# A change to a kernel

A Trainium2 kernel in Tile. Each change is traced through the code before it is run; then its result is given, and at the end why.

## The inputs

From the reference program:

~~~python
D_MODEL = 1024
BATCH = 1
SEQ = 2048
DEPTH = 2
N_MIXERS = 2
N_ATTN_LAYERS = (DEPTH + 1) // 2
N_POOL_LAYERS = DEPTH // 2
N_HEADS = 16
QK_NOPE_DIM = 64
QK_ROPE_DIM = 32
V_HEAD_DIM = 64
Q_LORA_RANK = 256
KV_LORA_RANK = 128
ROPE_THETA = 10000.0
Q_BLOCK = 128
POOL_WINDOWS = (2, 4, 8, 16)
N_POOL_GROUPS = 4
POOL_GROUP_DIM = D_MODEL // N_POOL_GROUPS
N_EXPERT_GROUPS = 8
EXPERTS_PER_GROUP = 8
N_EXPERTS = N_EXPERT_GROUPS * EXPERTS_PER_GROUP
TOP_K_IN_GROUP = 2
D_EXPERT = 256
EXPERT_BLOCK = 128
DEEPNORM_ALPHA = (2 * DEPTH) ** 0.25
DEEPNORM_BETA = (8 * DEPTH) ** -0.25
LN_EPS = 1e-5
RMS_EPS = 1e-6
kernel_name = 'mla_pool_hier_moe_deepnorm'
_drawn_inputs = setup_inputs
def setup_inputs(seed: int = 0) -> dict:
    key = jax.random.key(seed)
    ks = jax.random.split(key, 24)
    f32 = jnp.float32
    nrm = lambda k, shape, s: jax.random.normal(k, shape, f32) * s
    LAT = Q_LORA_RANK + KV_LORA_RANK + QK_ROPE_DIM
    return {
        'x': jax.random.normal(ks[0], (BATCH, SEQ, D_MODEL), f32),
        'positions': (jnp.arange(SEQ, dtype=jnp.int32)[None, :]
                      + jax.random.randint(ks[1], (BATCH, 1), 0, 4096, dtype=jnp.int32)),
        'ln_g': 1.0 + nrm(ks[2], (DEPTH, 2, D_MODEL), 0.02),
        'ln_b': nrm(ks[3], (DEPTH, 2, D_MODEL), 0.02),
        'mla_w_in': nrm(ks[4], (N_ATTN_LAYERS, D_MODEL, LAT), D_MODEL ** -0.5),
        'mla_q_norm': 1.0 + nrm(ks[5], (N_ATTN_LAYERS, Q_LORA_RANK), 0.02),
        'mla_w_uq': nrm(ks[6], (N_ATTN_LAYERS, Q_LORA_RANK, N_HEADS * (QK_NOPE_DIM + QK_ROPE_DIM)), Q_LORA_RANK ** -0.5),
        'mla_kv_norm': 1.0 + nrm(ks[7], (N_ATTN_LAYERS, KV_LORA_RANK), 0.02),
        'mla_w_ukv': nrm(ks[8], (N_ATTN_LAYERS, KV_LORA_RANK, N_HEADS * (QK_NOPE_DIM + V_HEAD_DIM)), KV_LORA_RANK ** -0.5),
        'mla_w_o': nrm(ks[9], (N_ATTN_LAYERS, N_HEADS * V_HEAD_DIM, D_MODEL), (N_HEADS * V_HEAD_DIM) ** -0.5 * DEEPNORM_BETA),
        'pool_w': nrm(ks[10], (N_POOL_LAYERS, N_POOL_GROUPS, POOL_GROUP_DIM, POOL_GROUP_DIM), POOL_GROUP_DIM ** -0.5 * DEEPNORM_BETA),
        'pool_b': nrm(ks[11], (N_POOL_LAYERS, D_MODEL), 0.02),
        'pool_scale': 1.0 + nrm(ks[12], (N_POOL_LAYERS, D_MODEL), 0.1),
        'moe_w_grp': nrm(ks[13], (DEPTH, D_MODEL, N_EXPERT_GROUPS), D_MODEL ** -0.5),
        'moe_b_grp': nrm(ks[14], (DEPTH, N_EXPERT_GROUPS), 0.01),
        'moe_w_exp': nrm(ks[15], (DEPTH, D_MODEL, N_EXPERTS), D_MODEL ** -0.5),
        'moe_b_exp': nrm(ks[16], (DEPTH, N_EXPERTS), 0.01),
        'moe_w1': nrm(ks[17], (DEPTH, N_EXPERTS, D_MODEL, D_EXPERT), D_MODEL ** -0.5),
        'moe_w3': nrm(ks[18], (DEPTH, N_EXPERTS, D_MODEL, D_EXPERT), D_MODEL ** -0.5),
        'moe_w2': nrm(ks[19], (DEPTH, N_EXPERTS, D_EXPERT, D_MODEL), D_EXPERT ** -0.5 * DEEPNORM_BETA),
    }
def setup_inputs(seed=0):
    import zlib
    import numpy as np
    out = dict(_drawn_inputs(seed))
    spreads = {}
    factors = {'mla_q_norm': 8.0,
     'mla_kv_norm': 8.0,
     'pool_b': 3.723,
     'moe_b_grp': 7.327,
     'moe_b_exp': 26.989}
    for name, (base, spread) in spreads.items():
        noise = np.random.default_rng([zlib.crc32(name.encode()), seed]).standard_normal(out[name].shape)
        drawn = base * np.exp(spread * noise) if base else spread * noise
        out[name] = __import__('jax').numpy.asarray(drawn.astype(out[name].dtype))
    for name, factor in factors.items():
        out[name] = (out[name] * factor).astype(out[name].dtype)
    return out
~~~

## The kernel

This version passes the check below. Parts that the changes do not touch are left out, as marked.

~~~python
import math
from contextlib import ExitStack
import numpy as np
import concourse.bass as bass
import concourse.tile as tile
from concourse import mybir
F32 = mybir.dt.float32
F32R = mybir.dt.float32r
BF16 = mybir.dt.bfloat16
I32 = mybir.dt.int32
U32 = mybir.dt.uint32
AF = mybir.ActivationFunctionType
ALU = mybir.AluOpType
AX = mybir.AxisListType
PSUM = bass.MemoryType.PSUM
DRAM = bass.MemoryType.DRAM
P = 128
S = 2048
D = 1024
NT = S // P
ND = D // P
NE = 64
# ... lines 23 to 28 stand in the diff
NBIG = 3
BIG_AT = 22
TABLE_AT = (20, 28, 36)
NBUF = 4
FAR = 8192
NWO = 5
LATE = -4
# ... lines 36 to 42 stand in the diff
NF = F // P
EMPTY = 1.0e6
H = 16
DN = 64
DR = 32
# ... lines 48 to 50 left out
LAT = QL + KL + DR
DQ = DN + DR
TB = 512
NB = S // TB
SCALE = DQ ** -0.5
RMS_EPS = 1e-6
LN_EPS = 1e-5
# ... lines 58 to 63 stand in the diff
    nc = tc.nc
    c = Consts()
    c.ident = pool.tile([P, P], F32, name="ident")
    nc.gpsimd.memset(c.ident, 1.0)
    nc.gpsimd.affine_select(c.ident, c.ident, pattern=[[-1, P]], compare_op=ALU.is_equal, fill=0.0,
                            base=0, channel_multiplier=1)
    c.ones = pool.tile([P, P], F32, name="ones")
    nc.gpsimd.memset(c.ones, 1.0)
    c.onesb = pool.tile([P, P], BF16, name="onesb")
    nc.gpsimd.memset(c.onesb, 1.0)
    c.trib = pool.tile([P, P], BF16, name="trib")
    nc.gpsimd.affine_select(c.trib, c.onesb, pattern=[[1, P]], compare_op=ALU.is_gt, fill=0.0,
                            base=0, channel_multiplier=-1)
# ... lines 77 to 88 stand in the diff
                            base=-HP, channel_multiplier=1)
    nc.gpsimd.affine_select(c.swap[:, HP:], c.ones[0:SL - HP, HP:], pattern=[[-1, HP]], compare_op=ALU.is_equal, fill=0.0,
                            base=0, channel_multiplier=1)
    c.iotai = pool.tile([P, P], I32, name="iotai")
    nc.gpsimd.iota(c.iotai, pattern=[[1, P]], base=0, channel_multiplier=0)
# ... lines 94 to 96 left out
    nc.gpsimd.iota(c.toki, pattern=[[P, NT]], base=1, channel_multiplier=1)
    c.tok1 = pool.tile([P, NT], F32, name="tok1")
    nc.vector.tensor_copy(c.tok1, c.toki)
    c.half = pool.tile([P, 2], F32, name="half")
    nc.vector.tensor_scalar(c.half[:, 0:1], c.tok1[:, 0:1], HP + 0.5, None, op0=ALU.is_lt)
    nc.vector.tensor_scalar(c.half[:, 1:2], c.tok1[:, 0:1], HP + 0.5, None, op0=ALU.is_gt)
    c.row = pool.tile([P, 1], F32, name="row")
    nc.vector.tensor_scalar(c.row, c.half[:, 1:2], float(-HP), -1.0, op0=ALU.mult, op1=ALU.add)
    nc.vector.tensor_tensor(c.row, c.row, c.tok1[:, 0:1], op=ALU.add)
    return c
def run_slots(starts):
    starts = {k: list(v) for k, v in starts.items()}
    active = []
    slot = min(starts)
# ... lines 111 to 121 left out
def split(nc, hi, lo, src, lo_engine=None):
    nc.scalar.copy(hi, src)
    (lo_engine or nc.vector).tensor_tensor(lo, src, hi.bitcast(F32), op=ALU.subtract)
# ... lines 125 to 139 left out
def rope_tables(tc, pool, w, positions, freq, cs):
# ... lines 141 to 146 left out
    def stages():
# ... lines 148 to 178 left out
        for j in range(P // DR):
            rows = slice(j * DR, (j + 1) * DR)
# ... lines 181 to 184 left out
def projections(tc, c, I, QN, QR, K, KR, V, CS, after):
    nc = tc.nc
    with ExitStack() as ctx, ExitStack() as ctxa:
        pa = ctxa.enter_context(tc.tile_pool(name="pj0", bufs=2, reuse_waits="tile"))
        psa = ctxa.enter_context(tc.tile_pool(name="pj_ps0", bufs=2, space=PSUM, reuse_waits="tile"))
        p1 = ctx.enter_context(tc.tile_pool(name="pj1", bufs=1, side="right", reuse_waits="tile"))
        p2 = ctx.enter_context(tc.tile_pool(name="pj2", bufs=2, side="right", reuse_waits="tile"))
        ps = ctx.enter_context(tc.tile_pool(name="pj_ps", bufs=2, side="right", space=PSUM, reuse_waits="tile"))
        xr = {}
        def load_x(t):
            xr[t] = pa.tile([P, ND, 256], F32, name="xr")
            for j in range(2 if t == 0 else 1):
                sl = slice(j * P, (j + 1) * P) if t == 0 else slice(0, 256)
# ... lines 198 to 201 left out
        def wsplit(wt, ap, lo_engine=None, width=1024):
            rows = max(1, width // wt[0].shape[2])
# ... lines 204 to 220 left out
        def latents(t):
# ... lines 222 to 224 left out
            yield from wait_stages(4)
# ... lines 226 to 228 left out
            for h in range(2):
                hs = slice(4 * h, 4 * h + 4)
# ... lines 231 to 248 left out
            ln = pa.tile([P, LAT], F32, name="ln")
# ... lines 250 to 272 left out
            pt = ps.tile([P, TB], F32, name="pt", bufs=4)
# ... lines 274 to 318 left out
                pv = ps.tile([P, TB], F32, name="pt", bufs=4)
# ... lines 320 to 347 left out
        base = 4 + 4 * 3 + 17
# ... lines 349 to 362 left out
class Router:
    def __init__(self, tc, c, pool, work, psum, psum1, w_grp, b_grp, w_exp, b_exp, tag):
        nc = tc.nc
        self.tc, self.nc, self.c = tc, nc, c
        self.work, self.psum = work, psum
        self.wr = pool.tile([P, ND, NG + NE], F32, name="wr")
        nc.sync.dma_start(self.wr[:, :, 0:NG], w_grp.rearrange("(k p) g -> p k g", p=P))
        nc.sync.dma_start(self.wr[:, :, NG:], w_exp.rearrange("(k p) g -> p k g", p=P))
        self.br = pool.tile([P, NG + NE], F32, name="br")
        nc.scalar.dma_start(self.br[:, 0:NG], b_grp.partition_broadcast(P))
        nc.scalar.dma_start(self.br[:, NG:], b_exp.partition_broadcast(P))
        self.ohsum = pool.tile([P, NE], BF16, name=f"ohsum{tag}")
        nc.gpsimd.memset(self.ohsum, 0.0)
        self.exp_ = pool.tile([P, NT, 2], F32, name=f"rexp{tag}")
        self.pos = pool.tile([P, NT, 2], F32, name=f"rpos{tag}")
        self.val = pool.tile([P, NT, 2, 2], F32, name=f"rval{tag}")
        for k in range(2):
            nc.gpsimd.tensor_scalar(self.val[:, :, k, 0], c.tok1, 1.0, float(k * S), op0=ALU.mult, op1=ALU.add)
        self.ptab = psum1.tile([P, P], F32, name="ptab")
        self.perm = pool.tile([P, 2, NE], F32, name=f"perm{tag}")
        self.order = pool.tile([1, NE], I32, name=f"order{tag}")
        self.big = pool.tile([P, NBIG], F32, name=f"big{tag}")
        self.arranged = False
    def tile(self, t, xT):
# ... lines 387 to 419 left out
        nc.vector.tensor_scalar(g8, gf, float(NJ), None, op0=ALU.mult)
# ... lines 421 to 426 left out
        ps = w.tile([P, 1], F32, name="ps", bufs=4)
        nc.scalar.activation(pe, em[:, 0:2], AF.Exp, bias=nem, accum_out=ps)
        den = w.tile([P, 1], F32, name="den", bufs=4)
        nc.vector.tensor_tensor(den, ps, gs, op=ALU.mult)
# ... lines 431 to 460 left out
    def arrange(self, twice):
# ... lines 462 to 469 left out
        above = w.tile([P, 2, NE], F32, name="ov", bufs=2)[:, 0]
        nc.vector.tensor_scalar(above, every, mine, None, op0=ALU.is_gt)
        rank = w.tile([P, 1], F32, name="erank", bufs=1)
        nc.vector.tensor_reduce(rank, above, axis=AX.X, op=ALU.add)
        late = w.tile([P, 1], F32, name="late", bufs=1)
        nc.vector.tensor_scalar(late, rank, NP - 0.5, None, op0=ALU.is_gt)
        col = w.tile([P, 1], F32, name="ecol", bufs=1)
        nc.vector.tensor_scalar(col, rank, -2.0, float(NE + NP - 1), op0=ALU.mult, op1=ALU.add)
        nc.vector.scalar_tensor_tensor(col, col, late, rank, op0=ALU.mult, op1=ALU.add)
        for v in range(2):
            nc.vector.tensor_scalar(self.perm[:, v, :], c.iota[:, 0:NE], col, c.half[:, v:v + 1], op0=ALU.is_equal, op1=ALU.mult)
# ... lines 481 to 484 left out
        nc.vector.tensor_copy(self.order, po[0:1, 0:NE])
        nc.vector.tensor_copy(self.big, po[:, 0:NBIG])
        self.arranged = True
    def finish(self, pool, tag):
        nc, c, w = self.nc, self.c, self.work
        val = w.tile([P, 2, NP], F32, name="fval", bufs=1)
        nc.gpsimd.memset(val, 0.0)
        flat = w.tile([P, P], F32, name="ohp", bufs=2)
        nc.vector.tensor_copy(flat, self.ptab)
        pt = self.psum.tile([P, 2, NE], F32, name="plog")
        nc.tensor.matmul(pt, flat, self.perm.rearrange("p v e -> p (v e)"), start=True, stop=True)
# ... lines 496 to 517 stand in the diff
        nc.vector.tensor_copy(v, val)
        val = v
    em = w.tile([P, n], F32, name="sre", bufs=1)
    nc.vector.tensor_scalar(em, val, 0.5, EMPTY, op0=ALU.is_lt, op1=ALU.mult)
    d = w.tile([P, n], F32, name="srd", bufs=1)
    nc.vector.scalar_tensor_tensor(d, val, -1.0, em, op0=ALU.add, op1=ALU.add)
    hi = w.tile([P, n], F32, name="srh", bufs=1)
    nc.vector.tensor_scalar(hi, d, S - 0.5, float(-S), op0=ALU.is_gt, op1=ALU.mult)
    isrc = pool.tile([P, n], I32, name=f"isrc{tag}")
    nc.vector.tensor_tensor(isrc, d, hi, op=ALU.add)
    idst = pool.tile([P, n], I32, name=f"idst{tag}")
    nc.vector.tensor_copy(idst, d)
    return isrc, idst
class Attention:
    def __init__(self, tc, c, QN, QR, K, KR, V, M, R, OT):
        self.tc, self.nc, self.c = tc, tc.nc, c
        self.QN, self.QR, self.K, self.KR, self.V, self.M, self.R, self.OT = QN, QR, K, KR, V, M, R, OT
        self.kt, self.vs, self.qs, self.live = {}, {}, {}, {}
        self.ready, self.loaded = set(), set()
        self.order = [(hp, b) for hp in range(H // 2) for b in range(NB)]
        self.ctx = ExitStack()
        self.maxima_of_all = self.all_maxima()
    def pool(self, name, bufs, **kw):
        return self.ctx.enter_context(self.tc.tile_pool(name=name, bufs=bufs, reuse_waits="tile", **kw))
    def begin(self):
# ... lines 543 to 548 left out
        nc.gpsimd.affine_select(self.maskb, self.maskb, pattern=[[-1, P]], compare_op=ALU.is_ge, fill=-1.0e30,
                                base=0, channel_multiplier=1)
        self.maskt = p0.tile([P, P], F32, name="maskt")
        nc.gpsimd.memset(self.maskt, 0.0)
        nc.gpsimd.affine_select(self.maskt, self.maskt, pattern=[[1, P]], compare_op=ALU.is_ge, fill=-1.0e30,
                                base=0, channel_multiplier=-1)
# ... lines 555 to 591 left out
    def maxima(self, hp, b):
# ... lines 593 to 615 left out
        pt = self.psm.tile([P, TB], F32, name="pm", bufs=2)
# ... lines 617 to 629 left out
    def finish(self, hp, b, po, acc):
# ... lines 631 to 662 left out
        queue = nc.scalar if (hp, b) == self.order[-1] else nc.sync
# ... lines 664 to 682 left out
    def apply(self, hp, b, k, pe, c0):
# ... lines 684 to 687 left out
        last = k == 4 * b + 3
# ... lines 689 to 696 left out
    def run(self, wo):
# ... lines 698 to 702 left out
        self.ps = self.pool("at_ps", 2, space=PSUM)
# ... lines 704 to 726 left out
        while pending:
            g = self.apply(*pending.pop(0))
            if g:
                active.append(g)
# ... lines 731 to 733 left out
        self.ctx.close()
def normalize(nc, w, z, total):
    nm = w.tile([P, 1], F32, name="lnnm", bufs=4)
    if total.shape[1] == 2:
        nc.vector.tensor_scalar(nm, total[:, 0:1], total[:, 1:2], -1.0 / D, op0=ALU.add, op1=ALU.mult)
    else:
        nc.vector.tensor_scalar(nm, total, -1.0 / D, None, op0=ALU.mult)
    yield
    sq = w.tile([P, D], BF16, name="lnsq", bufs=1)
# ... lines 743 to 745 left out
    nc.vector.tensor_scalar(rs, rs, 1.0 / D, LN_EPS, op0=ALU.mult, op1=ALU.add)
    rsqrt(nc, w, rs)
    nb = w.tile([P, 1], F32, name="lnnb", bufs=4)
    nc.vector.tensor_tensor(nb, nm, rs, op=ALU.mult)
# ... lines 750 to 761 stand in the diff
        nc = self.nc
        yield from normalize(nc, self.work, z, total)
        yield
        nc.gpsimd.tensor_tensor(z, z, self.g, op=ALU.mult)
        yield
        nc.vector.tensor_tensor(dst, z, self.b, op=ALU.add)
def transposed(nc, c, ps, work, x, out):
    xT = work.tile([P, ND, P], F32, name="rxT")
    out.append(xT)
    for half in range(2):
        pt = ps.tile([P, 4, P], F32, name="rpt", bufs=2)
        for j in range(4):
            k = half * 4 + j
            nc.tensor.transpose(pt[:, j, :], x[:, k * P:(k + 1) * P], c.ident)
        yield
        nc.scalar.copy(xT[:, half * 4:half * 4 + 4, :], pt)
class OutWeights:
    def __init__(self, tc, I, pool):
        self.nc, self.w_o = tc.nc, I["w_o"]
        self.parts = [self.pair(pool, k) for k in range(NWO)]
    @staticmethod
    def pair(pool, k):
        return [pool.tile([P, D], F32R, name=f"wo{s}{k}") for s in "HL"]
    def fill(self, k, raw):
        self.nc.sync.dma_start(raw, self.w_o[k * P:(k + 1) * P, :])
        split(self.nc, *self.parts[k], raw)
def output_projection(tc, c, I, wo, OT, X1, rt_pool, prefetch):
    nc = tc.nc
    with ExitStack() as ctx:
        p1 = ctx.enter_context(tc.tile_pool(name="op1", bufs=1, reuse_waits="tile"))
        ps = ctx.enter_context(tc.tile_pool(name="op_ps", bufs=2, space=PSUM, reuse_waits="tile"))
        ps1 = ctx.enter_context(tc.tile_pool(name="op_ps1", bufs=1, space=PSUM, reuse_waits="tile"))
        w = ctx.enter_context(tc.tile_pool(name="op2", bufs=2, reuse_waits="tile"))
        for k in range(NWO, ND):
            wo.parts.append(wo.pair(p1, k))
            wo.fill(k, w.tile([P, D], F32, name="z", bufs=4))
# ... lines 798 to 800 left out
        def token_tile(t):
            sl = slice(t * P, (t + 1) * P)
# ... lines 803 to 809 left out
            for half in range(2):
                pz = ps.tile([P, 512], F32, name="pz", bufs=3)
                hs = slice(half * 512, half * 512 + 512)
# ... lines 813 to 823 left out
            xT = []
            yield from transposed(nc, c, ps1, w, z, xT)
            yield
            yield from rt.tile(t, lambda k: xT[0][:, k, :])
# ... lines 828 to 832 left out
def residual(nc, w, X, Y, sl, out, loads, x=None):
    t0 = sl.start
    ya = w.tile([P, D], F32, name="rya", bufs=6)
    nc.sync.dma_start(ya, Y[sl, :])
    yb = w.tile([P, D], F32, name="ryb")
    loads.append(nc.sync.dma_start(yb, Y[t0 + S:t0 + S + P, :]))
    if x is None:
        x = w.tile([P, D], F32, name="rx")
        nc.sync.dma_start(x, X[sl, :])
    yield
    nc.gpsimd.tensor_tensor(ya, ya, yb, op=ALU.add)
    yield
    total = w.tile([P, 1], F32, name="rtotal", bufs=4)
    nc.vector.scalar_tensor_tensor(ya, x, ALPHA, ya, op0=ALU.mult, op1=ALU.add, accum_out=total)
    out += [ya, total]
class PoolMixer:
    def __init__(self, tc, c, I, pool):
        self.tc, self.c, self.I = tc, c, I
        self.band = [pool.tile([P, 4, P], F32, name=f"band{i}") for i in range(3)]
        self.pw = pool.tile([P, 4, 2, F], F32, name="pw")
        self.ag = pool.tile([P, D], F32, name="ag")
        self.gcol = pool.tile([P, ND], F32, name="gcol")
        self.cpair = pool.tile([P, D], F32R, name="cpair")
        self.csel = pool.tile([P, P], F32R, name="csel")
    def build(self, row, square):
        nc, c, I = self.tc.nc, self.c, self.I
        pw, ag, gcol, cpair = self.pw, self.ag, self.gcol, self.cpair
# ... lines 860 to 866 stand in the diff
            nc.gpsimd.affine_select(same, c.ones, pattern=[[1, P]], compare_op=ALU.is_ge, fill=0.0,
                                    base=0, channel_multiplier=-1)
            nc.gpsimd.affine_select(same, same, pattern=[[-1, P]], compare_op=ALU.is_gt, fill=0.0,
                                    base=win, channel_multiplier=1)
            cnt = square()
            nc.vector.tensor_scalar(cnt, c.iota, 1.0, float(win), op0=ALU.add, op1=ALU.min)
            nc.vector.reciprocal(cnt, cnt)
            nc.vector.tensor_tensor(first, same, cnt, op=ALU.mult)
            nc.vector.tensor_tensor(first, first, c.ident, op=ALU.subtract)
            nc.vector.scalar_tensor_tensor(same, same, 1.0 / win, c.ident, op0=ALU.mult, op1=ALU.subtract)
            nc.gpsimd.memset(before, 1.0 / win)
            nc.gpsimd.affine_select(before, before, pattern=[[-1, P]], compare_op=ALU.is_gt, fill=0.0,
                                    base=win - P, channel_multiplier=1)
        yield
        psc = row()
        nc.scalar.dma_start(psc, I["pool_scale"].partition_broadcast(P))
# ... lines 883 to 888 stand in the diff
                                               pw[:, g, k, :], op0=ALU.mult, op1=ALU.mult)
        yield
        nc.vector.tensor_tensor(const, const, psc, op=ALU.mult)
        lb = row()
        nc.scalar.dma_start(lb, I["ln_b"][0, 1].partition_broadcast(P))
        nc.vector.scalar_tensor_tensor(const, lb, ALPHA, const, op0=ALU.mult, op1=ALU.add)
        nc.scalar.copy(cpair, const)
        nc.vector.tensor_tensor(cpair[HP:], const[HP:], cpair[HP:].bitcast(F32), op=ALU.subtract)
        one = square()
        nc.vector.tensor_tensor(one[:, 0:1], c.ident[:, 0:1], c.ident[:, HP:HP + 1], op=ALU.add)
        nc.vector.tensor_copy(self.csel, one[:, 0:1].broadcast_to([P, P]))
def pool_layer(tc, c, I, mixer, X1, Y, X3, rt_pool, prefetch):
    nc = tc.nc
    with ExitStack() as ctx:
        p1 = ctx.enter_context(tc.tile_pool(name="pl1", bufs=1, reuse_waits="tile"))
        ps = ctx.enter_context(tc.tile_pool(name="pl_ps", bufs=2, space=PSUM, reuse_waits="tile"))
        ps1 = ctx.enter_context(tc.tile_pool(name="pl_ps1", bufs=1, space=PSUM, reuse_waits="tile"))
        w = ctx.enter_context(tc.tile_pool(name="pl2", bufs=2, reuse_waits="tile"))
        band, pw, ag, cpair, csel = mixer.band, mixer.pw, mixer.ag, mixer.cpair, mixer.csel
        x2s, loads = {}, []
        n2 = rt = None
        def token_tile(t):
            sl = slice(t * P, (t + 1) * P)
# ... lines 912 to 920 left out
            for half in range(2):
                pt = ps1.tile([P, 4, P], F32, name="rpt", bufs=2)
# ... lines 923 to 933 left out
            for half in range(2):
                hs = slice(half * 512, half * 512 + 512)
# ... lines 936 to 948 left out
            xT = []
            yield from transposed(nc, c, ps1, w, x3, xT)
            yield
            yield from rt.tile(t, lambda k: xT[0][:, k, :])
# ... lines 953 to 964 left out
class Moe:
    def __init__(self, tc, c, X, Y, w1, w3, w2, wpool, tag):
        self.tc, self.nc, self.c = tc, tc.nc, c
        self.X, self.Y = X, Y
        self.w1, self.w3, self.w2 = w1, w3, w2
        self.wpool, self.tag = wpool, tag
        self.w, self.scat, self.last = {}, [], {}
        pairs = list(range(NBIG, NBIG + BIG_AT)) + list(range(NBIG)) + list(range(NBIG + BIG_AT, NP))
        self.jobs = [(kind, p) for p in pairs for kind in ("xab" if p < NBIG else "ab")]
        self.experts = [p + NP * side for p in pairs for side in range(2)]
    def load(self, number, pool=None):
        nc = self.nc
        e = nc.values_load(number, engines=[mybir.EngineType.SP], min_val=0, max_val=NE - 1,
                           skip_runtime_bounds_check_because="a number of an expert, or 0 past the list's end")
        pool = pool or self.wpool
        w13 = pool.tile([P, ND, 2, F], F32, name="w13")
        nc.sync.dma_start(w13[:, :, 0, :], self.w1[e].rearrange("(k p) f -> p k f", p=P))
        nc.sync.dma_start(w13[:, :, 1, :], self.w3[e].rearrange("(k p) f -> p k f", p=P))
# ... lines 983 to 988 stand in the diff
            bounds_check=S - 1, oob_is_err=False)
        return xg
    def scatter(self, y, idx):
        st = self.nc.gpsimd.indirect_dma_start(
            out=self.Y, out_offset=bass.IndirectOffsetOnAxis(ap=idx, axis=0), in_=y, in_offset=None,
            bounds_check=2 * S - 1, oob_is_err=False)
        for s in self.scat:
            self.tc.declare_no_dep(st.ins, s.ins, reason="every row of the result is written once")
        self.scat.append(st)
    def load_next(self, until, extra):
        i = len(self.w)
        j = self.experts[i]
        self.w[j] = self.load(self.r.order[0:1, j:j + 1], extra if i % NBUF >= 3 and i < until else None)
    def gather_job(self, g):
        kind, p = self.wide[g]
# ... lines 1004 to 1010 stand in the diff
        nc = self.nc
        for half in range(2):
            pt = self.psum.tile([P, 4, P], F32, name="pt", bufs=2)
            for j in range(4):
                k = half * 4 + j
                nc.tensor.transpose(pt[:, j], xg[:, k * P:(k + 1) * P], self.c.ident)
            hi, lo = (t[:, half * 4:half * 4 + 4, 0:P] for t in xT)
            split(nc, hi, lo, pt)
# ... lines 1019 to 1051 stand in the diff
    def down(self, hT, w2, y1=None, yb=None):
        nc = self.nc
        y = self.pool.tile([P, D], F32, name="y", bufs=2) if y1 is None else y1
        for half in range(2):
            hs = slice(half * 512, half * 512 + 512)
            wH, wL = (self.pool.tile([P, NF, 512], F32R, name=f"w2{s}", bufs=2) for s in "HL")
            split(nc, wH, wL, w2[:, :, hs], nc.gpsimd)
            py = self.psum.tile([P, 512], F32, name="py", bufs=2)
            for k in range(NF):
                for a, b in ((0, wH), (1, wH), (0, wL)):
                    nc.tensor.matmul(py, hT[a][:, k, :], b[:, k], start=(k == 0 and b is wH and a == 0),
                                     stop=(k == NF - 1 and b is wL))
            if y1 is None:
# ... lines 1065 to 1071 stand in the diff
            yield
        self.r = rt()
        for i in range(3):
            with self.tc.issue_after(last().ins):
                self.load_next(0, None)
            yield
    def main(self, rt, pool, psum, extra, until, aside):
        self.r, self.pool, self.psum = rt, pool, psum
        nc, r = self.nc, rt
        self.xg = [pool.tile([P, D], F32, name=f"xg{i}", bufs=1) for i in range(3)]
        self.xb = pool.tile([3 * HB, D], F32, name="xb", bufs=1)
        yb = pool.tile([2 * HB, D], F32, name="yb", bufs=1)
        for t in self.xg + [self.xb]:
            nc.gpsimd.memset(t, 0.0)
        self.wide = [j for j in self.jobs if j[0] != "b"]
        self.extra = []
        xT, hT, y1 = {}, {}, None
        def turn(g):
            xT[self.wide[g]] = self.new_xT()
            self.turn(self.xg[g % 3], xT[self.wide[g]])
# ... lines 1092 to 1094 left out
        self.turn_b(self.wide[0][1], xT[self.wide[0]])
        at = -1
        for i, job in enumerate(self.jobs + [None]):
            kind, p = job or (None, None)
            if job and kind != "b":
                g = self.wide.index(job)
            if job:
                e = self.experts.index(p + NP * (kind == "b"))
                while len(self.w) < min(NE, e + (NBUF + 1 if e + NBUF < until else 4)):
                    self.load_next(until, extra)
                if e == until + 1 and at < e:
                    aside = aside()
                at = e
# ... lines 1108 to 1114 stand in the diff
                if after[0] == "a":
                    self.turn_b(after[1], xT[after])
            elif until >= NE:
                aside = aside()
            if i == 0:
                self.counts()
            if i > 0:
                kind0, q = self.jobs[i - 1]
                w2 = self.w[q + NP * (kind0 == "b")][1]
                if kind0 == "x":
                    self.scatter(self.down(hT.pop(i - 1), w2), self.extra[q][2])
# ... lines 1126 to 1137 stand in the diff
                if at > until or not job:
                    next(aside, None)
                if i in TABLE_AT:
                    j = len(self.extra)
                    self.extra.append(self.table(r.big[:, j:j + 1], float(P), j))
    def counts(self):
        nc, c, r, pool = self.nc, self.c, self.r, self.pool
        def col(name, n=1):
            return pool.tile([NE, n], F32, name=name, bufs=1)
        pc = self.psum.tile([P, 2, F], F32, name="ph", bufs=2)
        nc.tensor.matmul(pc[:NE, 0, 0:1], r.ohsum, c.onesb[:, 0:1], start=True, stop=True)
        own = col("cown", 2)
        nc.vector.tensor_copy(own[:, 0:1], pc[:NE, 0, 0:1])
        nc.vector.tensor_copy(own[:, 1:2], c.tok1[:NE, 0:1])
        perm = r.perm[:NE, 0, :]
        other = col("other", NE)
        nc.gpsimd.memset(other[:, 0:NP], 0.0)
        nc.vector.tensor_copy(other[:, NP:], perm[:, 0:NP])
        pc = self.psum.tile([P, 2, F], F32, name="ph", bufs=2)
        nc.tensor.matmul(pc[:NE, 0, 0:2], perm, own, start=True, stop=True)
        nc.tensor.matmul(pc[:NE, 0, 2:3], other, own[:, 0:1], start=True, stop=True)
        cnt = col("cnt", 3)
        nc.vector.tensor_copy(cnt, pc[:NE, 0, 0:3])
        lim, first = col("lim"), col("cfirst")
# ... lines 1162 to 1168 stand in the diff
        nc.vector.tensor_scalar(thr, c.iota[:NE, 0:S // P], float(P), lim, op0=ALU.mult, op1=ALU.add)
        cmp = col("cmp", S // P)
        nc.vector.tensor_scalar(cmp, thr, cnt[:, 0:1], None, op0=ALU.is_lt)
        ov = col("ov1")
        nc.vector.tensor_reduce(ov, cmp, axis=AX.X, op=ALU.add)
        pcum = self.psum.tile([P, 2, F], F32, name="ph", bufs=2)
        nc.tensor.matmul(pcum[:NE, 0, 0:1], c.triinc[:NE, :NE], ov, start=True, stop=True)
        cum = col("cum", 2)
        nc.vector.tensor_copy(cum[:, 1:2], pcum[:NE, 0, 0:1])
        nc.vector.tensor_tensor(cum[:, 0:1], cum[:, 1:2], ov, op=ALU.subtract)
        member, after = col("member", NE), col("after", NE)
        nc.vector.tensor_scalar(member, c.iota[:NE, 0:NE], cum[:, 0:1], None, op0=ALU.is_ge)
        nc.vector.tensor_scalar(after, c.iota[:NE, 0:NE], cum[:, 1:2], None, op0=ALU.is_ge)
        nc.vector.tensor_tensor(member, member, after, op=ALU.subtract)
        first = col("first")
        nc.vector.tensor_scalar(first, cum[:, 0:1], float(-P), lim, op0=ALU.mult, op1=ALU.add)
        vals = col("vals", 2 * NE)
        nc.vector.tensor_scalar(vals[:, 0:NE], member, cnt[:, 1:2], None, op0=ALU.mult)
        nc.vector.tensor_scalar(after, member, float(FAR), float(-FAR), op0=ALU.mult, op1=ALU.add)
        nc.vector.tensor_scalar(vals[:, NE:], member, first, None, op0=ALU.mult)
        pb = self.psum.tile([P, 2, F], F32, name="ph", bufs=2)
# ... lines 1190 to 1204 left out
    def table(self, expert, first, tag):
        nc, c, r, pool = self.nc, self.c, self.r, self.pool
        sel = pool.tile([P, NT * 2], F32, name="sel", bufs=1)
        nc.vector.tensor_scalar(sel, r.exp_.rearrange("p t k -> p (t k)"), expert, None, op0=ALU.is_equal)
        vs = pool.tile([P, NT * 2, 2], F32, name="vs", bufs=1)
        nc.vector.tensor_tensor(vs, r.val.rearrange("p t k v -> p (t k) v"),
# ... lines 1211 to 1213 left out
        pt = self.psum.tile([P, NF, P], F32, name="pt2", bufs=1)
        for i in range(NT * 2):
            oh = pool.tile([P, P], F32, name="ohv", bufs=2)
            nc.vector.tensor_scalar(oh, c.iota, pr[:, i:i + 1], None, op0=ALU.is_equal)
            nc.tensor.matmul(pt[:, 0, 0:2], oh, vs[:, i, :], start=(i == 0), stop=(i == NT * 2 - 1))
        g = pool.tile([P, 1], F32, name=f"govf{tag}", bufs=1)
        nc.vector.tensor_copy(g, pt[:, 0, 1:2])
# ... lines 1221 to 1227 stand in the diff
            joh = pool.tile([P, NE], F32, name="joh", bufs=1)
            nc.vector.tensor_scalar(joh, c.iota[:, 0:NE], self.jt, None, op0=ALU.is_equal)
            jm = pool.tile([P, 2, NE], F32, name="jm", bufs=1)
            nc.vector.tensor_tensor(jm, self.bl, joh.unsqueeze(1).broadcast_to([P, 2, NE]), op=ALU.mult)
            eb = pool.tile([P, 2], F32, name="eb", bufs=1)
            nc.vector.tensor_reduce(eb, jm, axis=AX.X, op=ALU.add)
            nc.vector.tensor_scalar(self.jt, self.jt, 1.0, None, op0=ALU.add)
            ei = pool.tile([1, 1], I32, name="eit", bufs=1)
            nc.vector.tensor_copy(ei, eb[0:1, 0:1])
            w13, w2 = self.load(ei)
# ... lines 1238 to 1244 stand in the diff
        dp = ctx.enter_context(tc.tile_pool(name="dram", bufs=1, space=DRAM))
        cp = ctx.enter_context(tc.tile_pool(name="consts", bufs=1, reuse_waits="tile"))
        X1 = dp.tile([S, D], F32, name="X1")
        X3 = dp.tile([S, D], F32, name="X3")
        Y = [dp.tile([2 * S, D], F32, name=f"Y{i}") for i in range(2)]
        QN = dp.tile([H, DN, S], F32, name="QN")
        QR = dp.tile([H, DR, S], F32, name="QR")
        K = dp.tile([H, DN, S], F32, name="K")
        KR = dp.tile([DR, S], F32, name="KR")
        CS = dp.tile([4, DR // 2, S], F32, name="CS")
        V = dp.tile([S, H * DV], F32, name="V")
        M = dp.tile([H // 2, NB, 8, P], F32, name="M")
        R = dp.tile([H // 2, NB, 2, 2 * TB], F32, name="R")
        OT = dp.tile([2, H * DV, S], F32, name="OT")
        c = make_consts(tc, cp)
        rp = ctx.enter_context(tc.tile_pool(name="rt", bufs=1, reuse_waits="tile"))
        attn = Attention(tc, c, QN, QR, K, KR, V, M, R, OT)
        projections(tc, c, I, QN, QR, K, KR, V, CS, attn.begin)
        wos = ctx.enter_context(ExitStack())
        wo = OutWeights(tc, I, wos.enter_context(tc.tile_pool(name="wo", bufs=1, side="right", reuse_waits="tile")))
        attn.run(wo)
        wp = ctx.enter_context(tc.tile_pool(name="wp", bufs=3, reuse_waits="tile"))
        moe = [Moe(tc, c, X, Y[i], I["w1"][i], I["w3"][i], I["w2"][i], wp, str(i)) for i, X in enumerate((X1, X3))]
        def experts(i, rt, until, aside):
            with tc.tile_pool(name="mp", bufs=2, reuse_waits="tile") as mp, tc.tile_pool(name="mps", bufs=2, space=PSUM, reuse_waits="tile") as mps, ExitStack() as ex:
                extra = ex.enter_context(tc.tile_pool(name="wx", bufs=1, side="right", reuse_waits="tile"))
                def stages():
                    ex.close()
                    return aside(lambda: mp.tile([P, D], F32, name="y", bufs=2), lambda: mp.tile([P, P], F32, name="ohv", bufs=2))
                moe[i].main(rt, mp, mps, extra, until, stages)
                moe[i].overflow()
        rt = output_projection(tc, c, I, wo, OT, X1, rp, moe[0].prefetch)
        wos.close()
        with ExitStack() as mix:
            mixers = []
            def mixing(row, square):
                pool = mix.enter_context(tc.tile_pool(name="mix", bufs=1, side="right", reuse_waits="tile"))
                mixers.append(PoolMixer(tc, c, I, pool))
# ... lines 1283 to 1296 stand in the diff
            norm = norms[0]
            norm.work = w
# ... lines 1299 to 1305 stand in the diff
            run_slots({t: [token_tile(t)] for t in range(NT)})
def kernel(**inputs):
    import concourse.bacc as bacc
    from concourse.bass_utils import run_bass_kernel_spmd
# ... lines 1310 to 1315 left out
    arrays = {
        "xT": a["x"][0].T,
# ... lines 1318 to 1341 left out
    I = {k[3:-5]: nc.dram_tensor(k, v.shape, mybir.dt.from_np(v.dtype), kind="ExternalInput").ap()
# ... lines 1343 to 1348 left out
~~~

## The check

Each version is built for the chip and then run in the instruction-level simulator with its race detector on. The run must end, and the outputs must be finite and agree with the reference within bounds. A version can fail by a data race, a semaphore race, a deadlock, NaN or inf, wrong values, a read of memory that it has not written, or a refusal by the build. The simulator fills memory that was never written with NaN and refuses most reads of bytes that still belong to an earlier tile. Tile gives a tile its slot at its first write; tiles of one tag take their slots in the order in which the code first writes them, while other ready work may be reordered; a deadlock over slots is found when the kernel is built. The race detector takes semaphore waits and drains, with what follows from them, as order. Queue order serves between TensorE's matmuls and transposes, except in the row-tile case below; on another engine it does not order a compute instruction's write after an earlier compute instruction's read, whatever the distance. It also counts as data races, when nothing orders them, two engines on one PSUM bank and 32-partition quadrant, reads included; two matmuls from different row tiles of one tiling mode into one bank and quadrant; and two Pool instructions in which different Q7 cores both read or both write the same 16 partitions, the cores being counted from each operand's start partition. A wait on an engine's compute instruction covers its earlier compute instructions. Most reads of SBUF or PSUM bytes last written under another tensor's name are refused, padding included.

## Change 1, to the kernel above

~~~diff
--- before.py
+++ after.py
@@ -23,6 +23,8 @@
 NP = NE // 2
 HP = P // 2
 HB = 32
+HN = 16
+WIDE = 16
 SL = P + HB
 ORDER_AT = 9
 FETCH_AT = 30
@@ -36,7 +38,6 @@
 ROPE_AT = 0
 MIX_AT = 44
 LAST_AT = 64
-NX = 4
 NG = 8
 NJ = 8
 F = 256
@@ -58,6 +59,8 @@
 ALPHA = 4 ** 0.25
 TWO_PI = 2 * math.pi
 PI_LO = 3.1415925
+def own_slots(p):
+    return HB if p < WIDE else HN
 class Consts:
     pass
 def make_consts(tc, pool):
@@ -77,12 +80,10 @@
     c.triinc = pool.tile([P, P], F32, name="triinc")
     nc.gpsimd.affine_select(c.triinc, c.ones, pattern=[[1, P]], compare_op=ALU.is_ge, fill=0.0,
                             base=0, channel_multiplier=-1)
-    c.fold = pool.tile([P, P], F32, name="fold")
-    nc.gpsimd.memset(c.fold[:, HB:HP], 0.0)
-    nc.gpsimd.affine_select(c.fold[:, 0:HB], c.ones[:, 0:HB], pattern=[[-1, HB]], compare_op=ALU.is_equal, fill=0.0,
-                            base=0, channel_multiplier=1)
-    nc.gpsimd.affine_select(c.fold[:, HP:], c.ones[:, HP:], pattern=[[1, HP]], compare_op=ALU.is_equal, fill=0.0,
-                            base=HP + 1 - SL, channel_multiplier=1)
+    flips = pool.tile([P, HP + HB - HN], F32, name="flips")
+    nc.gpsimd.affine_select(flips, c.ones[:, 0:flips.shape[1]], pattern=[[1, flips.shape[1]]], compare_op=ALU.is_equal, fill=0.0,
+                            base=1 - HP - HB, channel_multiplier=1)
+    c.flip = {n: flips[:, HB - n:HB - n + HP] for n in (HB, HN)}
     c.swap = pool.tile([SL - HP, P], F32, name="swap")
     nc.gpsimd.memset(c.swap[:, HB:HP], 0.0)
     nc.gpsimd.affine_select(c.swap[:, 0:HB], c.ones[0:SL - HP, 0:HB], pattern=[[-1, HB]], compare_op=ALU.is_equal, fill=0.0,
@@ -496,22 +497,26 @@
         tab = w.tile([P, 2, NE], F32, name="rk", bufs=2)
         nc.vector.tensor_copy(tab, pt)
         pf = self.psum.tile([P, 2, NP], F32, name="plog")
-        nc.tensor.matmul(pf, c.fold, tab[:, :, NP:], start=True, stop=True)
+        sh, own = slice(HP, P), slice(0, HP)
+        wide, narrow = (HB, slice(0, WIDE)), (HN, slice(WIDE, NP))
+        for n, ps in (wide, narrow):
+            for v in range(2):
+                nc.tensor.matmul(pf[sh, v, ps], c.flip[n], tab[:, v, NP + ps.start:NP + ps.stop], start=True, stop=True)
         fb = w.tile([P, 2, NP], F32, name="ffb", bufs=1)
-        nc.vector.tensor_copy(fb, pf)
-        sh, own, few = slice(HP, P), slice(0, HP), slice(0, HB)
+        nc.vector.tensor_copy(fb[sh], pf[sh])
         free = w.tile([P, NP], F32, name="ffree", bufs=1)
         nc.vector.tensor_scalar(free[sh], tab[sh, 0, 0:NP], 0.5, None, op0=ALU.is_lt)
         for v in range(2):
             nc.vector.tensor_tensor(fb[sh, v, :], fb[sh, v, :], free[sh], op=ALU.mult)
         nc.vector.tensor_copy(val[own, 0, :], tab[own, 0, 0:NP])
         nc.vector.tensor_tensor(val[sh, 0, :], tab[sh, 0, 0:NP], fb[sh, 0, :], op=ALU.add)
-        nc.vector.tensor_copy(val[few, 1, :], fb[few, 0, :])
+        for n, ps in (wide, narrow):
+            nc.vector.tensor_copy(val[0:n, 1, ps], tab[0:n, 0, NP + ps.start:NP + ps.stop])
         self.isrc, self.idst = slot_rows(nc, w, pool, val.rearrange("p a b -> p (a b)"), NE, tag)
         self.gate = pool.tile([P, NE], F32, name=f"gate{tag}")
         nc.vector.tensor_copy(self.gate[:, 0:NP], tab[:, 1, 0:NP])
         nc.vector.tensor_copy(self.gate[own, NP:], fb[sh, 1, :])
-        nc.vector.tensor_copy(self.gate[HP:HP + HB, NP:], fb[few, 1, :])
+        nc.vector.tensor_copy(self.gate[HP:HP + HB, NP:], tab[0:HB, 1, NP:])
 def slot_rows(nc, w, pool, val, n, tag):
     if val.space != bass.MemoryType.SB:
         v = w.tile([P, n], F32, name="srv", bufs=1)
@@ -750,12 +755,11 @@
     yield
     nc.scalar.activation(z, z, AF.Identity, bias=nb, scale=rs)
 class Norm:
-    def __init__(self, tc, pool, work, g, b, tag, queue=None):
+    def __init__(self, tc, pool, work, g, b, tag, queue=None, tiles=None):
         nc = tc.nc
         self.nc, self.work = nc, work
         queue = queue or nc.scalar
-        self.g = pool.tile([P, D], F32, name=f"lng{tag}")
-        self.b = pool.tile([P, D], F32, name=f"lnb{tag}")
+        self.g, self.b = tiles or (pool.tile([P, D], F32, name=f"ln{x}{tag}") for x in "gb")
         queue.dma_start(self.g, g.partition_broadcast(P))
         queue.dma_start(self.b, b.partition_broadcast(P))
     def __call__(self, dst, z, total):
@@ -860,7 +864,6 @@
         nc.scalar.dma_start(pw, I["pool_w"].rearrange("g (k p) d -> p g k d", p=P))
         nc.scalar.dma_start(gcol, I["ln_g"][0, 1].rearrange("(k p) -> p k", p=P))
         nc.scalar.dma_start(ag, I["ln_g"][0, 1].partition_broadcast(P))
-        nc.vector.tensor_scalar(ag, ag, ALPHA, None, op0=ALU.mult)
         for g, win in enumerate((2, 4, 8, 16)):
             yield
             first, same, before = (b[:, g, :] for b in self.band)
@@ -883,6 +886,7 @@
         const = row()
         nc.scalar.dma_start(const, I["pool_b"].partition_broadcast(P))
         yield
+        nc.vector.tensor_scalar(ag, ag, ALPHA, None, op0=ALU.mult)
         for g in range(4):
             for k in range(2):
                 nc.vector.scalar_tensor_tensor(pw[:, g, k, :], psc[:, g * F:(g + 1) * F], gcol[:, 2 * g + k:2 * g + k + 1],
@@ -983,6 +987,10 @@
         w2 = pool.tile([P, NF, D], F32, name="w2")
         self.loaded = nc.sync.dma_start(w2, self.w2[e].rearrange("(k p) d -> p k d", p=P))
         return w13, w2
+    def spare(self, name):
+        t = self.wpool.tile([P, ND, 2, F] if name == "w13" else [P, NF, D], F32, name=name)
+        t = t.rearrange("p a b c -> p (a b c)" if name == "w13" else "p a b -> p (a b)")
+        return [t[:, i:i + D] for i in range(0, t.shape[1], D)]
     def gather(self, xg, idx):
         self.last["Pool"] = self.nc.gpsimd.indirect_dma_start(
             out=xg, out_offset=None, in_=self.X, in_offset=bass.IndirectOffsetOnAxis(ap=idx, axis=0),
@@ -1004,7 +1012,8 @@
         self.gather(self.xg[g % 3], self.extra[p][1] if kind == "x" else self.r.isrc[:, p:p + 1])
         if kind == "a":
             b = p % 3 * HB
-            self.gather(self.xb[b:b + HB], self.r.isrc[0:HB, NP + p:NP + p + 1])
+            n = own_slots(p)
+            self.gather(self.xb[b:b + n], self.r.isrc[0:n, NP + p:NP + p + 1])
     def new_xT(self):
         return [self.pool.tile([P, ND, SL], F32R, name=f"xT{s}", bufs=2) for s in "HL"]
     def turn(self, xg, xT):
@@ -1019,33 +1028,31 @@
     def turn_b(self, p, xT):
         nc = self.nc
         pt = self.psum.tile([P, ND, HB], F32, name="ptb", bufs=1)
-        b = p % 3 * HB
+        b, n = p % 3 * HB, own_slots(p)
         for k in range(ND):
-            nc.tensor.transpose(pt[:, k, :], self.xb[b:b + HB, k * P:(k + 1) * P], self.c.ident[b:b + HB, b:b + HB])
-        split(nc, xT[0][:, :, P:], xT[1][:, :, P:], pt)
-    def up(self, xT, which, w13, gate):
+            nc.tensor.transpose(pt[:, k, :n], self.xb[b:b + n, k * P:(k + 1) * P], self.c.ident[b:b + n, b:b + n])
+        split(nc, xT[0][:, :, P:P + n], xT[1][:, :, P:P + n], pt[:, :, :n])
+    def up(self, xT, rows, w13, gate):
         nc = self.nc
-        n = SL - HP if which else P
-        sl = slice(SL - n if which else 0, SL if which else P)
+        n = rows.stop - rows.start
         ph = self.psum.tile([P, 2, F], F32, name="ph", bufs=2)
         for k0 in range(0, ND, 2):
             wH, wL = (self.pool.tile([P, 2, 2, F], F32R, name=f"w{s}", bufs=3) for s in "HL")
             split(nc, wH, wL, w13[:, k0:k0 + 2])
             for k in range(2):
                 for a, b in ((0, wH), (1, wH), (0, wL)):
-                    nc.tensor.matmul(ph[:n], xT[a][:, k0 + k, sl], b[:, k], start=(k0 + k == 0 and b is wH and a == 0),
+                    nc.tensor.matmul(ph[:n], xT[a][:, k0 + k, rows], b[:, k], start=(k0 + k == 0 and b is wH and a == 0),
                                      stop=(k0 + k == ND - 1 and b is wL))
         sg = self.pool.tile([P, F], F32, name="sg", bufs=1)
         self.last["Act"] = nc.scalar.activation(sg[:n], ph[:n, 0, :], AF.Silu)
         h = self.pool.tile([P, F], F32, name="h", bufs=2)
         self.last["DVE"] = nc.vector.scalar_tensor_tensor(h[:n], sg[:n], gate[:n], ph[:n, 1, :], op0=ALU.mult, op1=ALU.mult)
         return h
-    def turn_h(self, h, which=0):
+    def turn_h(self, h, n=P, order=None):
         nc = self.nc
-        n = SL - HP if which else P
         pt = self.psum.tile([P, NF, P], F32, name="pt2", bufs=1)
         for k in range(NF):
-            nc.tensor.matmul(pt[:, k, :], h[:n, k * P:(k + 1) * P], self.c.swap if which else self.c.ident, start=True, stop=True)
+            nc.tensor.matmul(pt[:, k, :], h[:n, k * P:(k + 1) * P], (self.c.ident if order is None else order)[:n], start=True, stop=True)
         hT = [self.pool.tile([P, NF, P], F32R, name=f"hT{s}", bufs=2) for s in "HL"]
         split(nc, *hT, pt)
         return hT
@@ -1065,7 +1072,7 @@
                 (nc.scalar.copy if half == 0 else nc.vector.tensor_copy)(y[:, hs], py)
             else:
                 nc.vector.tensor_tensor(y1[HP:, hs], y1[HP:, hs], py[HP:, :], op=ALU.add)
-                nc.scalar.copy(yb[:, hs], py[0:HB, :])
+                nc.scalar.copy(yb[:, hs], py[0:yb.shape[0], :])
         return y
     def prefetch(self, rt, last):
         while rt() is None or not rt().arranged:
@@ -1108,7 +1115,8 @@
                 if kind != "b" and g + 2 < len(self.wide):
                     self.gather_job(g + 2)
                 gate = self.extra[p][0] if kind == "x" else r.gate[:, p + NP * (kind == "b")].unsqueeze(1)
-                h = self.up(xT["a" if kind == "b" else kind, p], kind == "b", self.w[p + NP * (kind == "b")][0], gate)
+                rows = slice(HP, P + own_slots(p)) if kind == "b" else slice(0, P)
+                h = self.up(xT["a" if kind == "b" else kind, p], rows, self.w[p + NP * (kind == "b")][0], gate)
                 if kind != "b" and g + 1 < len(self.wide):
                     turn(g + 1)
                 after = self.jobs[i + 1] if i + 1 < len(self.jobs) else (None, None)
@@ -1126,12 +1134,12 @@
                 elif kind0 == "a":
                     y1 = self.down(hT.pop(i - 1), w2)
                 else:
-                    b = q % 2 * HB
-                    self.down(hT.pop(i - 1), w2, y1, yb[b:b + HB])
+                    b, n = q % 2 * HB, own_slots(q)
+                    self.down(hT.pop(i - 1), w2, y1, yb[b:b + n])
                     self.scatter(y1, r.idst[:, q:q + 1])
-                    self.scatter(yb[b:b + HB], r.idst[0:HB, NP + q:NP + q + 1])
+                    self.scatter(yb[b:b + n], r.idst[0:n, NP + q:NP + q + 1])
             if job:
-                hT[i] = self.turn_h(h, kind == "b")
+                hT[i] = self.turn_h(h, HP + own_slots(p), self.c.swap) if kind == "b" else self.turn_h(h)
             with ExitStack() as behind:
                 for x in self.last.values():
                     behind.enter_context(self.tc.issue_after(x.ins))
@@ -1162,7 +1170,9 @@
         nc.vector.tensor_scalar(lim, cnt[:, 2:3], float(HP), float(P), op0=ALU.max, op1=ALU.min)
         nc.vector.tensor_scalar(first, c.tok1[:NE, 0:1], NP + 0.5, float(HB), op0=ALU.is_lt, op1=ALU.mult)
         nc.vector.scalar_tensor_tensor(lim, lim, -1.0, first, op0=ALU.mult, op1=ALU.add)
-        more = col("more")
+        fewer, more = col("fewer"), col("more")
+        nc.vector.tensor_scalar(fewer, c.tok1[:NE, 0:1], NP + WIDE + 0.5, float(HN - HB), op0=ALU.is_gt, op1=ALU.mult)
+        nc.vector.tensor_tensor(lim, lim, fewer, op=ALU.add)
         nc.vector.tensor_scalar(more, c.tok1[:NE, 0:1], NBIG + 0.5, float(P), op0=ALU.is_lt, op1=ALU.mult)
         nc.vector.scalar_tensor_tensor(lim, lim, float(SL), more, op0=ALU.add, op1=ALU.add)
         thr = col("thr", S // P)
@@ -1221,7 +1231,7 @@
         return (g, *slot_rows(nc, pool, pool, pt[:, 0, 0:1], 1, f"ovf{tag}"))
     def overflow(self):
         nc, tc, c, pool = self.nc, self.tc, self.c, self.pool
-        why = "4096 choices leave fewer than 64 blocks without a slot, which begin at 97 tokens of a pair"
+        why = "4096 choices leave fewer than 64 blocks without a slot, which begin at 81 tokens of a pair"
         n = nc.values_load(self.total, min_val=0, max_val=NE, skip_runtime_bounds_check_because=why)
         with tc.For_i(0, n):
             self.scat = []
@@ -1238,7 +1248,7 @@
             g, isrc, idst = self.table(eb[:, 0:1], eb[:, 1:2], "")
             xT = self.new_xT()
             self.turn(self.gather(self.xg[0], isrc), xT)
-            self.scatter(self.down(self.turn_h(self.up(xT, 0, w13, g)), w2), idst)
+            self.scatter(self.down(self.turn_h(self.up(xT, slice(0, P), w13, g)), w2), idst)
 def program(tc, I, out):
     nc = tc.nc
     with ExitStack() as ctx:
@@ -1283,14 +1293,15 @@
                 return mixers[0].build(row, square)
             experts(0, rt, MIX_AT, mixing)
             rt = pool_layer(tc, c, I, mixers[0], X1, Y[0], X3, rp, moe[1].prefetch)
-        last, norms, xs = ctx.enter_context(ExitStack()), [], []
+        norms, xs = [], []
         def ending(row, square):
-            pool = last.enter_context(tc.tile_pool(name="fin0", bufs=1, side="right", reuse_waits="tile"))
             with tc.issue_after(moe[1].loaded.ins):
-                norms.append(Norm(tc, pool, None, I["ln_g"][1, 1], I["ln_b"][1, 1], "11", nc.sync))
-                for t in range(NX):
-                    xs.append(pool.tile([P, D], F32, name=f"fx{t}"))
-                    nc.sync.dma_start(xs[t], X3[t * P:(t + 1) * P, :])
+                gb = moe[1].spare("w2")
+                norms.append(Norm(tc, None, None, I["ln_g"][1, 1], I["ln_b"][1, 1], "11", nc.sync, gb))
+                for name in ("w13", "w13", "w2"):
+                    for x in moe[1].spare(name):
+                        nc.sync.dma_start(x, X3[len(xs) * P:(len(xs) + 1) * P, :])
+                        xs.append(x)
             yield
         experts(1, rt, LAST_AT, ending)
         with tc.tile_pool(name="fin2", bufs=6, reuse_waits="tile") as w:
@@ -1299,7 +1310,7 @@
             def token_tile(t):
                 sl = slice(t * P, (t + 1) * P)
                 z = []
-                yield from residual(nc, w, X3, Y[1], sl, z, [], xs[t] if t < NX else None)
+                yield from residual(nc, w, X3, Y[1], sl, z, [], xs[t] if t < len(xs) else None)
                 o = w.tile([P, D], F32, name="fo")
                 yield from norm(o, *z)
                 nc.scalar.dma_start(out[sl, :], o)
~~~

### Trace

1. Hunks in order.
- Constants: `HN = 16`, `WIDE = 16`, `own_slots(p)` = 32 for p < 16, else 16; `NX` removed.
- `make_consts`: `c.fold` [128,128] replaced by `flips` [128,80]; `c.flip[32]` = columns 0:64, `c.flip[16]` = columns 16:80.
- `Router.finish`: four matmuls into `pf[64:128]` (tag "plog"); `fb[sh]` only; `val` and `gate` own slots read from `tab`.
- `Norm`: optional `tiles`.
- `PoolMixer.build`: the scaling of `ag` moves later.
- `Moe.spare`: new tiles of tags "w13", "w2" in pool `wp` (bufs=3).
- `gather_job`, `turn_b`, `up`, `turn_h`, `down`, `main`: row counts follow `own_slots`; tiles `xb`, "ptb", "xTH/L", "ph", "pt2", `yb`.
- `counts`: `fewer` lowers `lim` by 16 for narrow pairs.
- `overflow`: text, and `slice(0, P)`.
- `ending`: pool "fin0" removed; g, b and `xs` come from `spare`.

2. `flips`. The select keeps p + j − 95 = 0. For `flip[32]`, output m takes row 95 − m: m = 0 takes 95, m = 63 takes 32. The old `fold` kept p + j − 95 = 0 on columns 64:128 (base 64 + 1 − 160), the same rows. For `flip[16]`, j = m + 16, so row 79 − m: 79 down to 16. A narrow expert therefore has own positions 0..15 and shared positions 16..79. All 80 columns are written by one instruction; the input `c.ones` starts at partition 0 as the output does.

3. Matmuls into `pf`. Output `pf[sh, v, ps]`: 64 partitions from 64, 16 fp32 columns; stationary [128,64], moving [128,16]. The output start 64 is a legal column tile. All four use K = 128 from partition 0, one row tile. Does `start=True` on the second spoil the first? The Trainium skill, PSUM — Partial Sum Buffer, states that the first-matmul flag clears bits over the bank and quadrants but not data; nothing accumulates here, so the four column ranges (v·32 + 0:16, v·32 + 16:32) keep their values. `tensor_copy(fb[sh], pf[sh])` reads exactly those. The remaining reads of `fb` are all `fb[sh, …]`, so the unwritten lower half is never read.

4. `val` and `gate`. `val[0:16, 1, 16:32]` is written for narrow pairs; rows 16:128 keep the `memset` 0 and become EMPTY. `gate[64:96, NP:]` copies `tab[0:32, 1, NP:]`; for a narrow pair `up` reads `gate[:80]`, so rows 64:80 = positions 0..15. The old code already copied partitions 0:32 into 64:96 on VectorE with one input.

5. Narrow "b" job, p = 16 (b = 32, n = 16) and p = 31 (b = 32); p = 17 gives b = 64. The gather writes `xb[b:b+16]`, the transposes read the same rows with `ident[b:b+16, b:b+16]`, starts 0/32/64. They write `pt[:, k, :16]`, and `split` reads `pt[:, :, :16]` and writes `xT[..., 128:144]`. `up` reads `rows = slice(64, 144)`, n = 80: columns 64:128 from `turn`, 128:144 from `turn_b`; 144:160 are neither written nor read. `turn_h` uses `swap[:80]`: column c < 32 takes row c + 64, so c < 16 takes own rows, columns 16:32 are zero; columns 64:128 take rows 0:64. All 128 columns of `pt[:, k, :]` are written. `down` copies `py[0:16]` to `yb[b:b+16]`, and the scatter reads those rows with `idst[0:16]`. Writer and reader ranges match throughout.

6. `lim`. Expert column j has `tok1` = j + 1; `> 48.5` selects j ≥ 48, that is pairs 16..31 of side b. Before: 160 − clamp(cnt_a, 64, 128) = 32 + free shared slots; now 16 + free. With cnt_a = 100 the free m are 36..63, positions 79 − 36 = 43 down to 16, capacity 44 = 160 − 100 − 16. Consistent. Blocks past the limit begin at 81 tokens of a pair, and 4096 choices leave fewer than 64 of them.

7. `ag`. The scaling is still one in-place instruction after its DMA and before `pool_layer` reads it; the loop between does not show `ag`. Whether `build` is driven to its end: `gcol`/`pw` stages follow it and were needed already.

8. `ending` timing. `until = LAST_AT = 64`: `e == until + 1` never holds, so `aside()` is called in the `elif until >= NE` branch; its `if` line is left out, and the `after` context places it at the end of the job list. `next(aside, None)` runs when `not job`, at the final i, after that trip's `down`. So the spare tiles are traced after every reader of `self.w`, and before `moe[1].overflow()`.

9. Slot count in `wp`, bufs = 3 per tag. `spare("w2")` for g, b: [128,2,1024] = 8 KiB, two views. Then "w13" twice: [128,8,2,256] = 16 KiB, four views each. Then "w2" again, two views. `xs` has 4 + 4 + 2 = 10 entries, rows 0..1279 of `X3`, in bounds. Held until "fin2": two "w13" slots, two "w2" slots. Each needs a slot freed by a main-loop weight tile, whose readers come earlier in the trace and do not depend on the spares.

10. Does the overflow loop starve? `w13, w2 = self.load(ei)` takes one tile of each tag per trip, from `self.wpool`; its readers `up` and `down` are in the same trip. Three slots minus two held leaves one per tag. The held tiles are released only in "fin2", after the loop, but the loop needs just the third slot, freed once the last main-loop `up`/`down` on it ends. Each trip uses that same slot. The tag is the explicit `name`, identical in `load` and `spare`; shapes are equal, so `wp` does not grow. No cycle forms. A third spare of either tag would have closed one; the count is two.

11. Names and writers. Every view of each spare tile is written by a DMA under that tile before its read: g, b by `queue.dma_start`, `xs[t]` by `nc.sync.dma_start`. `residual` reads `xs[t]` for t < 10 and loads "rx" for t = 10..15. `issue_after(moe[1].loaded.ins)` is evaluated before `overflow` reassigns `loaded`, so it names the last main load. The writes over old weights wait on slot release, which Tile orders.

12. Space falls: "fin0" (6 × 4 KiB) goes, `flips` is 320 B against 512 B; two small `col` tiles are added. No PSUM tile grows.

13. Weighing. No certain fault appears. The riskiest new access is the reuse of `wp` slots across the `For_i` of `overflow`, closed by `for name in ("w13", "w13", "w2")` against `bufs=3`, which leaves one slot per tag. Next come the offset matmul output `pf[sh]` and the 16-row transposes, both at legal starts. The residual risk is a slot deadlock or build refusal there. The version is expected to pass.

Verdict before the run: it passes the check (chance of passing: 77 in 100).

### Result

The version passed the check.

## Why change 1 passed

A near version deadlocked:

~~~text
DeadlockException: Deadlock detected!
Tile w13_31959 (needed by I-31935, BassTileLoopBlock from kernel.py::1237) is waiting for a slot of tag 'w13' (without tag= or offset=, a tile's tag is its name) of pool 'wp' (bufs=3); all of that tag's slots are held by w13_31913, w13_31918, w13_31923.
If the tiles on a line above must be live at the same time, raise bufs= for their tag or give some of them another tag.
  line 1358, in kernel: with tile.TileContext(nc) as tc:
~~~

From that version to this one:

~~~diff
--- before.py
+++ after.py
@@ -39,5 +39,4 @@
 MIX_AT = 44
 LAST_AT = 64
-NX = 12
 NG = 8
 NJ = 8
@@ -1300,8 +1299,7 @@
                 gb = moe[1].spare("w2")
                 norms.append(Norm(tc, None, None, I["ln_g"][1, 1], I["ln_b"][1, 1], "11", nc.sync, gb))
-                while len(xs) < NX:
-                    for x in moe[1].spare("w13"):
-                        t = len(xs)
-                        nc.sync.dma_start(x, X3[t * P:(t + 1) * P, :])
+                for name in ("w13", "w13", "w2"):
+                    for x in moe[1].spare(name):
+                        nc.sync.dma_start(x, X3[len(xs) * P:(len(xs) + 1) * P, :])
                         xs.append(x)
             yield
@@ -1313,5 +1311,5 @@
                 sl = slice(t * P, (t + 1) * P)
                 z = []
-                yield from residual(nc, w, X3, Y[1], sl, z, [], xs[t] if t < NX else None)
+                yield from residual(nc, w, X3, Y[1], sl, z, [], xs[t] if t < len(xs) else None)
                 o = w.tile([P, D], F32, name="fo")
                 yield from norm(o, *z)
~~~

The narrowest place is the slot count of pool `wp` (`bufs=3`). `spare` takes tiles of the tags "w13" and "w2" that `load` uses. They stay live until `residual` and `norm` read them in "fin2", traced after the `For_i` of `overflow`, where `self.load(ei)` needs one tile of each tag.

The line that keeps it right is `for name in ("w13", "w13", "w2")`. With `gb = moe[1].spare("w2")` it holds two "w13" and two "w2" slots, leaving one of each for the loop, and gives 4 + 4 + 2 = 10 views; `t < len(xs)` follows that count.

The near version ran `while len(xs) < NX` with `NX = 12` and four views per `spare("w13")`: three tiles, every slot of the tag. The message names `w13_31959`, needed by the loop block `I-31935`, waiting while `w13_31913`, `w13_31918` and `w13_31923` hold all slots. Line 1237 of the near version is `with tc.For_i(0, n):` in `overflow`, and the only "w13" tile in that loop is the one from `self.load(ei)`. The three holders are the spares, since the weight tiles of `main` have all their readers before the loop. Their readers follow the loop and the loop waits for a slot, so the build found the cycle and gave no program.

The rule comes from the message: tiles of one tag live together cannot exceed `bufs`. The same `load` stands in both versions; here the free third slot protects it. The version on a chip: not run.

The trace in hindsight. Step 10 decided it: three slots less two held leaves one per tag, and the near version's deadlock confirms its remark that a third spare closes a cycle. These two statements are false, and neither touches the verdict. Step 12 counts two new `col` tiles, but only `fewer` is new; `more` stood before. Step 8 calls the `if` line of `elif until >= NE` left out, but it is the printed `if job:`, which places the call at the final trip as the step concluded. Step 7 guessed that `build` is driven to its end; step 6 took the meaning of `cnt` partly from unprinted lines. The pass settles the doubts of step 13 for the build and simulator: no slot deadlock, and `pf[sh]` and the 16-row transposes were accepted. An expert overflowing a narrow pair's limit is not shown as exercised.

To carry over. When tiles are borrowed from a tagged pool and held past a later loop that allocates the same tag, count the held tiles per tag against `bufs` and confirm that enough slots remain for one trip of the loop.
